# Two conditioned layers: bidirectional delta-rule mixing, then a gated pooling MLP

A Trainium2 kernel in Tile, and a series of changes to it. Each change is traced through the code, then its result is given.

The kernel streams weights through `wchunk`, which splits each fp32 chunk into a high part H and a remainder L, so that three matmuls replace one fp32 product. Phase 1 projects keys and values, turns the gate rows into per-token columns (eg, ke, egl, beta, ngc, xb), and spills K and V to DRAM. Phase 2 runs four groups of four heads: it builds decay-weighted matrices U and aT from PSUM products, inverts the triangular blocks, and walks the chunks in two directions. Output projections, a second normalisation and a gated MLP follow, while `ada_step` computes the conditioning columns in small units between weight chunks. Tiles rotate through the slots of their tags, and the framework orders writers and readers by the dependencies it records.

## The inputs

The reference program's inputs, by name, type and shape:

~~~text
x: float32 [1, 256, 2048]
c: float32 [1, 2048]
ctx: float32 [1, 256, 2048]
c_ctx: float32 [2048]
ada_w: float32 [2, 2048, 6144]
ada_b: float32 [2, 6144]
norm_w: float32 [2, 2048]
e_w_in: float32 [1, 2048, 16448]
e_conv_qkv: float32 [1, 3, 6144]
e_a_log: float32 [1, 2, 16]
e_dt_bias: float32 [1, 2, 16]
e_head_norm: float32 [1, 128]
e_conv_b: float32 [1, 3, 2048]
e_w_out: float32 [1, 4096, 2048]
o_w_in: float32 [1, 2048, 10240]
o_ln_w: float32 [1, 2048]
o_ln_b: float32 [1, 2048]
o_w_s: float32 [1, 16, 128, 128]
o_b_s: float32 [1, 16, 128]
o_pool_w: float32 [1, 4, 512, 512]
o_pool_scale: float32 [1, 2048]
o_w_out: float32 [1, 4096, 2048]
final_norm_w: float32 [2048]
~~~

## The kernel

This version passes the check below. Parts that the changes do not touch are left out, as marked.

~~~python
from contextlib import ExitStack
import numpy as np
import concourse.bass as bass
import concourse.tile as tile
from concourse import mybir
from concourse._compat import with_exitstack
F32 = mybir.dt.float32
BF16 = mybir.dt.bfloat16
F32R = mybir.dt.float32r
I32 = mybir.dt.int32
AF = mybir.ActivationFunctionType
ALU = mybir.AluOpType
PSUM = bass.MemoryType.PSUM
P = 128
D = 2048
KT = 16
NB = (4, 3, 2)
SLOTS = (3, 2)
HEAD = 3
KV = (0, 1, 2)
EPS = 1e-6
NH = 16
ORDER = ((2, 3, 0, 1), (3, 2, 1, 0))
FCUT = (0, 3, 7, 12, 16)
TAIL = (5, 6)
HP = 1
FINK = 2
RATE = (2.5, 0.6, 1.2, 0.4)
LP = (0.5, 0.5, 0.4, 0.2)
CHUNKS = (1, 2, 4, 4, 5)
RADII = (1, 2, 4, 8)
def _blk(w, cols):
    k, n = w.shape
    return np.ascontiguousarray(
        w.reshape(k // P, P, n // cols, cols).transpose(2, 1, 0, 3)
    ).reshape(n // cols, P, (k // P) * cols)
def _col(v):
    return np.ascontiguousarray(v.reshape(-1, P).T)
def _consts():
    i = np.arange(P)
# ... lines 41 to 107 left out
def body(ctx: ExitStack, tc: tile.TileContext, T, dbg=None):
    nc = tc.nc
    dbg = dbg or {}
    V, S, PE, G = nc.vector, nc.scalar, nc.tensor, nc.gpsimd
    dma = nc.sync.dma_start
    qdma = nc.gpsimd.dma_start
    def pool(name, bufs=1, space=None, stack=ctx, side=None):
        kw = {} if space is None else {"space": space}
        if space is None:
            kw["reuse_waits"] = "tile"
        if side is not None:
            kw["side"] = side
        return stack.enter_context(tc.tile_pool(name=name, bufs=bufs, **kw))
    def tap(name, t):
        if name in dbg:
            dma(dbg[name], t)
# ... lines 124 to 130 left out
    cols = const.tile([P, 371], F32, name="cols")
    dma(cols, T["cols"])
    cst = const.tile([P, 578], F32, name="cst")
# ... lines 134 to 139 left out
    hn5 = const.tile([P, 1], F32, name="hn5")
    V.tensor_scalar(hn5, hnorm, 0.5, None, ALU.mult)
    def sigmoid(dst, e, src):
        V.tensor_scalar(dst, src, 0.0, None, ALU.is_ge)
        V.tensor_scalar(e, src, -1.0, None, ALU.mult)
        V.tensor_tensor(e, e, src, ALU.min)
        S.activation(e, e, AF.Exp)
        V.tensor_tensor(dst, dst, e, ALU.max)
        V.tensor_scalar(e, e, 1.0, None, ALU.add)
        V.reciprocal(e, e)
        V.tensor_tensor(dst, dst, e, ALU.mult)
    cs = const.tile([P, KT, 2], F32, name="cs")
    csf = cs.rearrange("p a b -> p (a b)")
    cse = const.tile([P, 2 * KT], F32, name="cse")
# ... lines 154 to 158 left out
    identr = const.tile([P, P], F32R, name="identr")
    mneg = const.tile([P, 2, P], F32R, name="mneg")
    selr = const.tile([P, 64], F32R, name="selr")
# ... lines 162 to 168 left out
    def wchunk(src, nk, rp=None, hp=None, lp=None, sz=1024, HL=None):
        if extra[0] and hp is None:
            extra[1] += 1
            rp, hp, lp = extra[0][extra[1] % len(extra[0])]
        raw = (rp or wrawp).tile([P, sz], F32, name="raw", tag="raw")
        dma(raw, src)
        H = HL[0] if HL else (hp or whp).tile([P, sz], F32R, name="H", tag="H")
        S.copy(H, raw)
        L = HL[1] if HL else (lp or wlp).tile([P, sz], F32R, name="L", tag="L")
        tick[3] += LP[tick[2]]
        if tick[3] >= 1.0:
            tick[3] -= 1.0
            G.tensor_tensor(L, raw, H, ALU.subtract)
        else:
            V.tensor_tensor(L, raw, H, ALU.subtract)
        tick[1] += tick[0]
        while tick[1] >= 1.0:
            tick[1] -= 1.0
            if tick[2] != 2 or ada_n[0] <= 12 * KT + FINK:
                ada_step()
        return [t.rearrange("p (k c) -> p k c", k=nk) for t in (H, L)]
    def proj(src, cols, acts, outs, shared, kts=KT):
        nk = 1024 // cols
        for c in range(kts // nk):
            H, L = wchunk(src[:, c * 1024:(c + 1) * 1024], nk)
            for kk in range(nk):
                k = c * nk + kk
                for n, o in enumerate(outs):
                    st = k == 0 and n % shared == 0
                    sp = k == kts - 1
                    wH, wL = (t[:, kk, n * P:(n + 1) * P] for t in (H, L))
                    m = len(acts)
                    for i, (w, t) in enumerate(((wH, 0), (wH, 1), (wL, 0))):
                        for e, a in enumerate(acts):
                            PE.matmul(o[:, e * 256:(e + 1) * 256] if m > 1 else o, w, a[t][:, k, :],
                                      start=st and i == 0 and e == 0, stop=sp and i == 2, skip_group_check=True)
    def projT_n(w, act, n, o, first, last, kks=(0, 1)):
        t = slice(n * P, (n + 1) * P)
        for c, H, L in w:
            for kk in kks:
                xH, xL = act(2 * c + kk)
                st, sp = first and c == w[0][0] and kk == kks[0], last and c == w[-1][0] and kk == kks[-1]
                PE.matmul(o, xH[:, t], H[:, kk, :], start=st, stop=False, skip_group_check=True)
                PE.matmul(o, xH[:, t], L[:, kk, :], start=False, stop=False, skip_group_check=True)
                PE.matmul(o, xL[:, t], H[:, kk, :], start=False, stop=sp, skip_group_check=True)
    def projT(src, act, outs, order, begin=True, end=True, tail=0, slots=()):
        order = list(order)
        groups = [[c] for c in order[:len(order) - tail]] + ([order[len(order) - tail:]] if tail else [])
        for group in groups:
            w = [(c, *wchunk(src[:, c * 1024:(c + 1) * 1024], 2, HL=slots[i] if len(group) > 1 and i < len(slots) else None))
                 for i, c in enumerate(group)]
            ends = (begin and group[0] == order[0], end and group[-1] == order[-1])
            if len(group) == 1:
                for kk in range(2):
                    for n, o in enumerate(outs):
                        projT_n(w, act, n, o, ends[0] and kk == 0, ends[1] and kk == 1, (kk,))
            else:
                for n, o in enumerate(outs):
                    projT_n(w, act, n, o, *ends)
    adap = pool("ada")
    modc = const.tile([P, 64], F32, name="modc")
    mod1 = modc[:, 16:48]
    segs = [(T["ada0g"], 0, 0, 0), (T["ada1"], 0, 16, None), (T["ada1"], D, 32, None), (T["ada1"], 2 * D, 48, 1)]
    araw, aacc, ada_n = {}, {}, [0]
    def ada_load(u):
        w, col = segs[u // 64][:2]
        k, col = u % KT, col + u // KT % 4 * 512
        araw[u] = adap.tile([P, 512], F32, name="araw", tag="araw", bufs=2)
        dma(araw[u], w[k * P:(k + 1) * P, col:col + 512])
    def ada_acc(u):
        k, raw = u % KT, araw.pop(u)
        if k == 0:
            aacc[u // KT] = adap.tile([P, 512], F32, name="acc", tag="acc", bufs=2)
            V.tensor_scalar(aacc[u // KT], raw, cs[:, 0, 0:1], None, ALU.mult)
        else:
            V.scalar_tensor_tensor(aacc[u // KT], raw, cs[:, k, 0:1], aacc[u // KT], ALU.mult, ALU.add)
    def ada_fin(s):
        out0, gate = segs[s // 4][2:]
        t = gp.tile([P, 132], F32, name="adc", tag="g")
        for n in range(4):
            PE.matmul(t[32 * n:32 * n + 32, 0:P], ones[:, 0:32], aacc[s][:, n * P:(n + 1) * P], start=True, stop=True)
        ts = adap.tile([P, P], F32, name="ads", tag="ads")
        S.copy(ts, t[:, 0:P])
        t = t[:, P:132]
        PE.matmul(t, ts, sel4, start=True, stop=True)
        c4 = out0 + 4 * (s % 4)
        V.tensor_tensor(modc[:, c4:c4 + 4], t, adabc[:, c4:c4 + 4], ALU.add)
        if gate is not None and s % 4 == 3:
            t = gp.tile([P, P], F32, name="adr", tag="g")
            PE.transpose(t[0:KT], modc[:, out0:out0 + KT], ident)
            r = adap.tile([KT, P], F32, name="arow", tag="ads")
            S.copy(r, t[0:KT])
            dma(rowd[gate].rearrange("(a b) -> a b", a=KT), r)
    ADA_N = 256 + 1 + FINK
    def ada_step(n=1):
        for _ in range(max(0, min(n, ADA_N - ada_n[0]))):
            u = ada_n[0]
            if u < 256:
                ada_load(u)
            if 1 <= u <= 256:
                ada_acc(u - 1)
            f = u - KT - FINK
            if f >= 0 and f % KT == 0:
                ada_fin(f // KT)
            ada_n[0] += 1
    hx_stack = ExitStack()
    hxp = pool("hx", stack=hx_stack, side="right")
    hxH = hxp.tile([P, KT, 256], F32R, name="hxH")
    hxL = hxp.tile([P, KT, 256], F32R, name="hxL")
    eg, ke, egl, beta, ngc, xb = (const.tile([P, 2, 4, NH], F32, name=n)
                                  for n in ("eg", "ke", "egl", "beta", "ngc", "xb"))
    gHL = const.tile([P, 512], F32R, name="gHL")
    nbr2 = const.tile([P, 2, 4, NH], F32, name="nbr2")
    nzs = const.tile([P, 2, 4, NH], F32, name="nzs")
    ksq = const.tile([P, 4, NH], F32, name="ksq")
    kr2 = const.tile([P, 4, NH], F32, name="kr2")
    yo = const.tile([P, 4, 256], F32, name="yo")
    nrs = const.tile([P, 4, NH], F32, name="nrs")
    conv5 = const.tile([P, 48, 3], F32, name="conv5")
    V.tensor_scalar(conv5, convq.rearrange("p (a b) -> p a b", a=48), 0.5, None, ALU.mult)
    convb_v = convb.rearrange("p (a b) -> p a b", a=16)
    def rsqrt(dst, src):
        n = src.free_size()
        t = rsp.tile([P, 16], F32, name="rst", tag="rst")[:, 0:n]
        y = rsp.tile([P, 16], F32, name="rsy", tag="rsy")[:, 0:n]
        if len(src.shape) == 3:
            t, y = (i.rearrange("p (a b) -> p a b", a=src.shape[1]) for i in (t, y))
        V.tensor_scalar(y.bitcast(I32), src.bitcast(I32), -0.5, float(0x5F3759DF), ALU.mult, ALU.add)
        for i in range(3):
            V.tensor_tensor(t, y, y, ALU.mult)
            V.scalar_tensor_tensor(t, t, -0.5, src, ALU.mult, ALU.mult)
            V.scalar_tensor_tensor(dst if i == 2 else y, t, 1.5, y, ALU.add, ALU.mult)
    def rstd_of(dst, ssq, n):
        V.tensor_scalar(ssq, ssq, 1.0 / n, EPS, ALU.mult, ALU.add)
        rsqrt(dst, ssq)
    def split(dstH, dstL, src):
        S.copy(dstH, src)
        V.tensor_tensor(dstL, src, dstH, ALU.subtract)
    def conv_rows(t, src, w, ctxlen):
        tx = t[:, 0:256].rearrange("p (r w) -> p r w", w=64)
        sx = src[:, 0:256].rearrange("p (r w) -> p r w", w=64)
        V.scalar_tensor_tensor(tx[:, :, 1:], sx[:, :, :-1], w[:, 0:1], tx[:, :, 1:], ALU.mult, ALU.add)
        V.scalar_tensor_tensor(tx[:, :, :-1], sx[:, :, 1:], w[:, 2:3], tx[:, :, :-1], ALU.mult, ALU.add)
        if ctxlen:
            V.scalar_tensor_tensor(t[:, 257:512], src[:, 256:511], w[:, 0:1], t[:, 257:512], ALU.mult, ALU.add)
            V.scalar_tensor_tensor(t[:, 256:511], src[:, 257:512], w[:, 2:3], t[:, 256:511], ALU.mult, ALU.add)
    def conv_silu(cp, dst, src, w, n):
        t = cp.tile([P, n], F32, name="ct", tag="ct")
        S.activation(t, src, AF.Copy, scale=w[:, 1:2])
        conv_rows(t, src, w, n == 512)
        th = cp.tile([P, n], F32, name="cth", tag="cth")
        S.activation(th, t, AF.Tanh)
        V.scalar_tensor_tensor(dst, th, 1.0, t, ALU.add, ALU.mult)
    with ExitStack() as ph1:
        hcp = pool("hc", stack=ph1)
        hcH = hcp.tile([P, KT, 256], F32R, name="hcH")
        hcL = hcp.tile([P, KT, 256], F32R, name="hcL")
        accp = pool("acc", stack=ph1)
        with ExitStack() as ph0:
            tp = pool("tok", stack=ph0)
            tw = pool("tokw", 2, stack=ph0)
            cs32 = tp.tile([P, KT, 32], F32, name="cs32")
            V.memset(cs32, 0.0)
            S.copy(cs32[:, :, 0:2], cs)
            k0r, k0p, k0l = pool("k0r", 3, stack=ph0), pool("k0", 2, stack=ph0), pool("k0l", 2, stack=ph0)
            acc = [accp.tile([P, 2, 512], F32, name="kacc", tag=f"kacc{b}") for b in range(6)]
            def ada_cols(j):
                m = gp.tile([P, 264], F32, name="adm", tag="g")
                for c in range(4):
                    raw = wrawp.tile([P, 1024], F32, name="raw", tag="raw")
                    dma(raw, T["ada0"][j][:, c * 1024:(c + 1) * 1024])
                    for kk in range(4):
                        PE.matmul(m[32 * kk:32 * kk + 32, 0:256], cs32[:, 4 * c + kk, :],
                                  raw[:, kk * 256:(kk + 1) * 256], start=c == 0, stop=c == 3, skip_group_check=True)
                ms = tw.tile([P, 256], F32, name="adms", tag="adms")
                V.tensor_copy(ms, m[:, 0:256])
                m2 = m[:, 256:260].rearrange("p (a b) -> p a b", a=2)
                for s in range(2):
                    PE.matmul(m2[:, s, :], ms[:, s * P:(s + 1) * P], cst[:, 576:578], start=True, stop=True)
                V.tensor_scalar(mods[:, 0, j, :], m2[:, 0, :], adab0[:, j:j + 1], None, ALU.add)
                V.tensor_scalar(mods[:, 1, j, :], m2[:, 1, :], b1[:, j:j + 1], normw[:, j:j + 1], ALU.add, ALU.mult)
            mods = tp.tile([P, 2, KT, 2], F32, name="mods")
            b1 = tp.tile([P, KT], F32, name="b1")
            V.tensor_scalar(b1, adab0[:, KT:2 * KT], 1.0, None, ALU.add)
            toks = []
            def load_consts():
                dma(cst, T["consts"][:, 0:578])
                S.copy(identr, ident)
                t = adap.tile([P, 512], F32, name="mn", tag="araw", bufs=2)[:, 0:256]
                dma(t, T["consts"][:, 578:834])
                S.copy(mneg, t.rearrange("p (a b) -> p a b", a=2))
                S.copy(selr, cst[:, 512:576])
            ssq = tp.tile([P, 4], F32, name="ssq")
            rst = tp.tile([P, 4], F32, name="rst")
            def load_tok(s):
                for n in (2 * s, 2 * s + 1):
                    t = tp.tile([P, D], F32, name=f"tok{n}")
                    dma(t, T[("x", "ctx")[s]][n % 2])
                    toks.append(t)
            def norm_tok(s):
                for n in (2 * s, 2 * s + 1):
                    junk = accp.tile([P, 2, 512], F32, name="junk", tag="kacc5")
# ... lines 371 to 378 left out
            def h_cols(j, srcs=(0, 1)):
                tr = gp.tile([P, 4, P], F32, name="trp", tag="g")
                for s in srcs:
                    aH, aL = ((hxH, hxL), (hcH, hcL))[s]
                    for n in (2 * s, 2 * s + 1):
                        PE.transpose(tr[:, n, :], toks[n][:, j * P:(j + 1) * P], ident)
                    hf = adap.tile([P, 512], F32, name="hf", tag="araw", bufs=2)[:, 0:256]
                    S.activation(hf, tr[:, 2 * s:2 * s + 2, :].rearrange("p a b -> p (a b)"), AF.Identity,
                                 scale=mods[:, 1, j, s:s + 1], bias=mods[:, 0, j, s:s + 1])
                    split(aH[:, j, :], aL[:, j, :], hf)
            def k_load(e, j):
                return [t[:, 0] for t in wchunk(T["wset"][e, j], 1, rp=k0r, hp=k0p, lp=k0l, sz=768)]
            def k_part(w, j, ps, first, last, srcs):
                for n in range(6):
                    wH, wL = (t[:, n * P:(n + 1) * P] for t in w)
                    for i, (w_, t) in enumerate(((wH, 0), (wH, 1), (wL, 0))):
                        for q in srcs:
                            a = ((hxH, hxL), (hcH, hcL))[q]
                            PE.matmul(ps[n][:, q * 256:(q + 1) * 256], w_, a[t][:, j, :],
                                      start=first and i == 0 and q == 0, stop=last and i == 2, skip_group_check=True)
            ssh = tp.tile([P, 4, 2], F32, name="ssh")
            load_tok(0)
# ... lines 401 to 408 left out
            for c, n in enumerate(CHUNKS):
                for e in range(2):
                    pp = [pj.tile([P, 2, 512], F32, name="pj", tag="pj") for _ in range(2)]
                    pg = [gp.tile([P, 512], F32, name="pg", tag="g") for _ in range(2)]
# ... lines 413 to 434 left out
        def row(name):
            return ap.tile([64, 512], F32, name=name)
        def ab_proj():
                nonlocal ab
                wab = ap.tile([P, KT, 64], F32, name="wab")
                dma(wab, T["wab"].rearrange("p (k c) -> p k c", k=KT))
                wHL = ap.tile([P, KT, P], F32R, name="wHL")
                split(wHL[:, :, 0:64], wHL[:, :, 64:128], wab)
                abp = gp.tile([P, 512], F32, name="abps", tag="g")
                for k in range(KT):
                    for t in range(2):
                        for e, a in enumerate(((hxH, hxL), (hcH, hcL))):
                            PE.matmul(abp[:, 256 * e:256 * e + 256], wHL[:, k, :], a[t][:, k, :],
                                      start=k == 0 and t == 0 and e == 0, stop=k == KT - 1 and t == 1,
                                      skip_group_check=True)
                ab, abl = row("ab"), row("a_")
                S.copy(abl, abp[64:128])
                V.tensor_tensor(ab, abp[0:64], abl, ALU.add)
        def ab_rows():
# ... lines 454 to 469 left out
                ea = ap.tile([64, 1], F32, name="ea")
# ... lines 471 to 475 left out
                off = ap.tile([64, 8, 4], F32, name="off")
# ... lines 477 to 491 left out
                gl = ap.tile([64, 4, 2], F32, name="gl")
                glf = gl.rearrange("p c s -> p (c s)")
                V.tensor_copy(glf[D0], c4[D0, :, 3, 15])
                V.tensor_copy(glf[D1], c4[D1, :, 0, 0])
                S.copy(gHL[0:64], gc)
                V.tensor_tensor(gHL[64:128], gc, gHL[0:64], ALU.subtract)
                def v4(t):
                    return t.rearrange("p (c s k) -> p c s k", c=4, s=2)
                w, ng, xr, er, kr, lr, br = (row(n) for n in ("w_", "ng", "xr", "er", "kr", "lr", "br"))
                V.tensor_scalar(ng, gc, -1.0, None, ALU.mult)
                V.tensor_tensor(w.rearrange("p (s k) -> p s k", s=8), glf.unsqueeze(2).to_broadcast([64, 8, 64]),
                                gc.rearrange("p (s k) -> p s k", s=8), ALU.subtract)
                V.tensor_copy(xr, ng)
                V.tensor_copy(er, gc)
                V.tensor_copy(kr, w)
                for d, dp in enumerate((D0, D1)):
                    fi, se = d, 1 - d
                    V.tensor_copy(v4(xr)[dp, :, fi, :], v4(w)[dp, :, fi, :])
# ... lines 510 to 515 left out
                for t in (er, kr, lr):
                    S.activation(t, t, AF.Exp)
                sigmoid(br, u, ab)
                for src, dst, o in ((er, eg, 0), (kr, ke, 0), (lr, egl, 0), (br, beta, 16), (ng, ngc, 0), (xr, xb, 0)):
                    t = gp.tile([P, 4, 2, 32], F32, name="rt", tag="g")
# ... lines 521 to 524 left out
        cp = pool("cv", 2, stack=ph1)
        ab_proj()
        def finish(b, ps):
            grp, kv, half = b // 4, b // 2 % 2, b % 2
            for n in range(2):
                h = grp * 4 + half * 2 + n
                w = conv5[:, 16 + 16 * kv + h, :]
                ft = cp.tile([P, 512], F32, name="kvT", tag="kvT")
                conv_silu(cp, ft, ps[:, n, :], w, 512)
                tr = gp.tile([P, 4, P], F32, name="kvp", tag="g")
                for m in range(4):
                    PE.transpose(tr[:, m, :], ft[:, m * P:(m + 1) * P], ident)
                tk = cp.tile([P, 4, P], F32, name="kvt", tag="kvt")
                if kv == 0:
                    dma(ktd[h], ft)
                    S.copy(tk, tr)
                    jk = cp.tile([P, P], F32, name="jk", tag="jk")
                    for m in range(4):
                        S.activation(jk, tk[:, m, :], AF.Square, accum_out=ksq[:, m, h:h + 1])
                    dma(kkd[h], tk.rearrange("p a b -> p (a b)"))
                else:
                    V.tensor_tensor(tk, tr, nrs[:, :, h:h + 1].to_broadcast([P, 4, P]), ALU.mult)
                    dma(vvd[h], tk.rearrange("p a b -> p (a b)"))
            if b % 4 == 1:
                hs = slice(grp * 4, grp * 4 + 4)
                V.tensor_scalar(kr2[:, :, hs], ksq[:, :, hs], EPS, None, ALU.add)
                rsqrt(nrs[:, :, hs], kr2[:, :, hs])
                V.scalar_tensor_tensor(nrs[:, :, hs], nrs[:, :, hs], -1.0, kr2[:, :, hs], ALU.mult, ALU.mult)
                V.reciprocal(kr2[:, :, hs], kr2[:, :, hs])
        early = [0, 1, 4, 5, 8, 9]
        for step, b in enumerate((12, 13, 2, 3, 6, 7, 10, 11, 14, 15)):
            if step == 3:
                tick[0], tick[2] = RATE[0], 0
            ps = pj.tile([P, 2, 512], F32, name="pj", tag="pj")
            proj(T["wkv"][b // 4, b // 2 % 2, b % 2], 256, [(hxH, hxL), (hcH, hcL)], [ps[:, 0, :], ps[:, 1, :]], 1)
# ... lines 560 to 564 left out
        extra[0] = []
    x1d = tc.dram_tile([2, P, D], F32, name="x1d")
    sq4 = const.tile([P, 2, 4], F32, name="sq4")
    rst1 = const.tile([P, 2], F32, name="rst1")
    rsq1 = const.tile([P, 2], F32, name="rsq1")
    def out_proj(wsrc, act, lay, xt, tmpp, pss, parts, tail, post, slots=()):
        for cb in range(4):
            cs_ = slice(cb * 512, (cb + 1) * 512)
            tl = tail if cb == 3 else 0
            if cb < len(pss):
                ps = [pss[cb][:, 0, :], pss[cb][:, 1, :]]
                projT(wsrc[cb], act, ps, parts[1], begin=False, tail=tl)
            else:
                if cb == 3:
                    ps = [gp.tile([P, 512], F32, name="pg", tag="g") for _ in range(2)]
                else:
                    ps = pj.tile([P, 2, 512], F32, name="pj", tag="pj")
                    ps = [ps[:, 0, :], ps[:, 1, :]]
                projT(wsrc[cb], act, ps, parts[0] + parts[1], tail=tl, slots=slots)
            gt = tmpp.tile([P, 512], F32, name="gts", tag="gts")
            dma(gt, rowd[lay:lay + 1, cs_].partition_broadcast(P))
            if cb == 0:
                for n in range(2):
                    dma(xt[n], (T["x"] if lay == 0 else x1d)[n])
            for n in range(2):
                t = tmpp.tile([P, 512], F32, name="opt", tag="opt")
                V.tensor_tensor(t, ps[n], gt, ALU.mult)
                V.tensor_tensor(xt[n][:, cs_], xt[n][:, cs_], t, ALU.add)
                S.activation(t, xt[n][:, cs_], AF.Square, accum_out=sq4[:, n, cb:cb + 1])
                post(cb, n)
    def load_y(H, L, g0, n, ld=dma):
        for c in range(n):
            t = wrawp.tile([P, 4, 256], F32, name="yld", tag="raw")
            ld(t, ydram[4 * (g0 + c):4 * (g0 + c) + 4].rearrange("k p t -> p k t"))
            c4 = slice(4 * (g0 % 4 + c), 4 * (g0 % 4 + c) + 4)
            split(H[:, c4, :], L[:, c4, :], t)
    tick[0], tick[2] = RATE[1], 1
    y_stack = ExitStack()
    with ExitStack() as ph2:
        A2 = pool("ga2", 2, stack=ph2)
        A = pool("ga", stack=ph2)
        I = pool("gi", stack=ph2)
        B = pool("gb", 2, stack=ph2)
        UT = I.tile([P, 2, 16, 64], F32, name="UT")
        V.memset(UT, 0.0)
        for grp in range(4):
            h0 = grp * 4
            hs = slice(h0, h0 + 4)
            KTt = A.tile([P, 4, 512], F32, name="KTt", tag="KTt")
            Kt = A.tile([P, 4, 4, P], F32, name="Kt", tag="Kt")
            Vn = A.tile([P, 4, 4, P], F32, name="Vn", tag="Vn")
            def kv_load(i):
                t, d = ((KTt, ktd), (Kt.rearrange("p h a b -> p h (a b)"), kkd),
                        (Vn.rearrange("p h a b -> p h (a b)"), vvd))[i]
                qdma(t, d[hs].rearrange("h p t -> p h t"))
# ... lines 620 to 622 left out
            QT = A2.tile([P, 4, 256], F32, name="QT", tag="QT")
            rqs = A2.tile([P, 2, 4], F32, name="rqs", tag="rqs")
            ps = pj.tile([P, 4, 256], F32, name="pj", tag="pj")
# ... lines 626 to 631 left out
            qs = [B.tile([P, 2, 256], F32, name="qs", tag="Es") for _ in range(2)]
            for e in range(2):
                S.activation(qs[e], QT[:, 2 * e:2 * e + 2, :], AF.Square)
            rt = gp.tile([P, 264], F32, name="rq", tag="g")
            for n in range(4):
                PE.matmul(rt[32 * n:32 * n + 32, 0:256], ones[:, 0:32], qs[n // 2][:, n % 2, :], start=True, stop=True)
            rs = B.tile([P, 256], F32, name="rs", tag="qs")
# ... lines 639 to 642 left out
            qe = A.tile([P, 2, 4], F32, name="qe", tag="qe")
# ... lines 644 to 646 left out
            za = A2.tile([P, 4, 256], F32, name="za", tag="za")
            ps = pj.tile([P, 4, 256], F32, name="pj", tag="pj")
# ... lines 649 to 654 left out
            with (tc.high_priority() if HP else ExitStack()):
# ... lines 656 to 658 left out
                aT = A.tile([P, 2, 2, 4, P], F32, name="aT", tag="aT")
                U = A.tile([P, 2, 4, 4, P], F32, name="U", tag="U")
                for h in range(4):
                    Gm = gp.tile([P, 4, P], F32, name="G", tag="g")
# ... lines 663 to 665 left out
                    Q = gp.tile([P, 2, P], F32, name="Q", tag="g")
# ... lines 667 to 669 left out
                    for d in range(2):
                        hd = h0 + h
                        E = gp.tile([P, 4, P], F32, name="E", tag="g")
                        r0 = 32 * d + hd
                        PE.matmul(E, selr[:, r0:r0 + 1].to_broadcast([P, P]),
                                  gHL.rearrange("p (c k) -> p c k", c=4), start=True, stop=False)
                        PE.matmul(E, identr, mneg[:, d:d + 1, :].to_broadcast([P, 4, P]), start=False, stop=True)
                        Es = B.tile([P, 4, P], F32, name="Es", tag="Es")
                        fi, se = slice(64 * d, 64 * d + 64), slice(64 - 64 * d, 128 - 64 * d)
                        for ch in range(4):
                            S.activation(Es[:, ch, fi], E[:, ch, fi], AF.Exp, bias=ngc[:, d, ch, hd:hd + 1])
                            S.activation(Es[:, ch, se], E[:, ch, se], AF.Exp, bias=xb[:, d, ch, hd:hd + 1])
                        for ch in range(4):
                            S.activation(Es[:, ch, :], Es[:, ch, :], AF.Copy, scale=nbr2[:, d, ch, hd:hd + 1])
                        V.tensor_tensor(U[:, d, :, h], Gm, Es, ALU.mult)
                        V.tensor_tensor(aT[:, d, :, h], Q, Es[:, 0:2], ALU.mult)
                Dg = I.tile([P, 32, 32], F32, name="Dg", tag="Dg")
                for d in range(2):
                    for b in range(4):
                        q = 32 * (2 * d + b // 2)
                        src = U[32 * b:32 * b + 32, d, :, :, 32 * b:32 * b + 32].rearrange("p c h i -> p (c h) i")
                        dst = Dg[q:q + 32, :, 16 * (b % 2):16 * (b % 2) + 16].rearrange("p s l -> p l s")
                        if b % 2:
                            S.copy(dst, src)
                        else:
                            V.tensor_copy(dst, src)
                LB = I.tile([P, 32, 32], F32, name="LB", tag="LB")
                V.transpose(LB[0:64], Dg[0:64])
                V.transpose(LB[64:128].rearrange("p a c -> p c a"), Dg[64:128])
                tmp = I.tile([P, 256], F32, name="ltmp", tag="ltmp")
# ... lines 700 to 706 left out
                DU = I.tile([P, 32, 32], F32, name="DU", tag="Dg")
                DT = I.tile([P, 32, 32], F32, name="DT", tag="DT")
# ... lines 709 to 726 left out
                PT = gp.tile([P, 16, 32], F32, name="PT", tag="g")
# ... lines 728 to 730 left out
                PTs = I.tile([P, 16, 32], F32, name="PTs", tag="LB")
                S.copy(PTs[:, 0:8, :], PT[:, 0:8, :])
                V.tensor_copy(PTs[:, 8:16, :], PT[:, 8:16, :])
                XT = gp.tile([P, 16, 32], F32, name="XT", tag="g")
# ... lines 735 to 738 left out
                X = gp.tile([P, 16, 32], F32, name="X", tag="g")
# ... lines 740 to 751 left out
                PTq = I.tile([P, 16, 64], F32, name="PTq", tag="DT")
                for e in range(2):
                    es = slice(8 * e, 8 * e + 8)
                    t = gp.tile([P, 8, 64], F32, name="P6", tag="g")
# ... lines 756 to 762 left out
                for e in range(2):
                    es = slice(8 * e, 8 * e + 8)
                    t = gp.tile([P, 8, 64], F32, name="X6", tag="g")
                    for i in range(8):
                        for d, (a, b) in enumerate(((lo, hi), (hi, lo))):
                            PE.matmul(t[a, i, :], PTq[b, 8 * e + i, :], Uv[b, d, 8 * e + i, b], start=True, stop=True)
                    S.copy(Uv[lo, 0, es, hi], t[lo])
                    V.tensor_copy(Uv[hi, 1, es, lo], t[hi])
                if grp == 0:
                    tap("U", U.rearrange("p d c h i -> p (d c h i)"))
                St = A.tile([P, 2, 4, P], F32, name="St", tag="St")
                oacc = [A.tile([P, 4, P], F32, name=f"oacc{c}", tag=f"oacc{c}") for c in range(2)]
                seen = set()
                for s in range(4):
                    for d in range(2):
                        ch = ORDER[d][s]
                        ct = slice(ch * P, (ch + 1) * P)
                        if s > 0:
                            kS = gp.tile([P, 4, P], F32, name="kS", tag="g")
                            for h in range(4):
                                PE.matmul(kS[:, h, :], KTt[:, h, ct], St[:, d, h, :], start=True, stop=True)
                            r = A.tile([P, 4, P], F32, name="r", tag=f"r{d}")
# ... lines 785 to 787 left out
                            if ch < 2:
                                QS = gp.tile([P, 4, P], F32, name="QS", tag="g")
                                for h in range(4):
                                    PE.matmul(QS[:, h, :], QT[:, h, ct], St[:, d, h, :], start=True, stop=True)
                                for h in range(4):
# ... lines 793 to 795 left out
                                    else:
                                        V.scalar_tensor_tensor(oacc[ch][:, h, :], QS[:, h, :], sc, oacc[ch][:, h, :],
                                                               ALU.mult, ALU.add)
                                seen.add(ch)
                        z = gp.tile([P, 4, P], F32, name="z", tag="g")
                        for h in range(4):
                            rh = r[:, h, :] if s > 0 else Vn[:, h, ch, :]
                            PE.matmul(z[:, h, :], U[:, d, ch, h, :], rh, start=True, stop=True)
                        if s < 3:
                            zk = A.tile([P, 4, P], F32, name="zk", tag=f"zk{d}")
                            for h in range(4):
                                S.activation(zk[:, h, :], z[:, h, :], AF.Copy, scale=nzs[:, d, ch, h0 + h:h0 + h + 1])
                        if ch < 2:
                            zs = A.tile([P, 4, P], F32, name="zs", tag=f"r{d}")
                            S.copy(zs, z)
                        if s < 3:
                            Sp = gp.tile([P, 4, P], F32, name="Sp", tag="g")
# ... lines 813 to 821 left out
                        if ch < 2:
                            az = gp.tile([P, 4, P], F32, name="az", tag="g")
# ... lines 824 to 828 left out
                ssq = A.tile([P, 2, 4], F32, name="oss", tag="oss")
                fac = A.tile([P, 2, 4], F32, name="fac", tag="fac")
                on = [A.tile([P, 4, P], F32, name="on", tag=f"r{c}") for c in range(2)]
# ... lines 832 to 837 left out
                for c in range(2):
                    V.tensor_tensor(on[c], oacc[c], fac[:, c].unsqueeze(2).to_broadcast([P, 4, P]), ALU.mult)
                    oT = gp.tile([P, 4, P], F32, name="oT", tag="g")
# ... lines 841 to 847 left out
            for j in range(FCUT[grp], FCUT[grp + 1]):
                ps = pj.tile([P, 4, 256], F32, name="pj", tag="pj")
                proj(T["wbb"][j], 512, [(hxH, hxL)], [ps[:, n, :] for n in range(4)], 2)
                cg = B.tile([P, 256], F32, name="cg", tag="ct")
                S.copy(cg, ps[:, 1, :])
                V.tensor_tensor(cg, cg, ps[:, 2, :], ALU.mult)
                t = B.tile([P, 256], F32, name="cbt", tag="cth")
# ... lines 855 to 858 left out
                th = B.tile([P, 256], F32, name="zb", tag="qs")
                S.activation(th, ps[:, 3, :], AF.Tanh, scale=0.5)
                V.scalar_tensor_tensor(th, th, 1.0, ps[:, 3, :], ALU.add, ALU.mult)
                yb = B.tile([P, 256], F32, name="yb", tag="yb")
                V.scalar_tensor_tensor(yb, th, 0.5, t, ALU.mult, ALU.mult)
                dma(ydram[16 + j], yb)
        hx_stack.close()
        ybp = pool("ybp", stack=y_stack, side="right")
        ybH = ybp.tile([P, 16, 256], F32R, name="ybH")
        ybL = ybp.tile([P, 16, 256], F32R, name="ybL")
        def yact(k):
            aH, aL = (yaH, yaL) if k < 16 else (ybH, ybL)
            return aH[:, k % 16, :], aL[:, k % 16, :]
        def out_part(order, begin=False):
            for cb in range(2):
                projT(T["wout0"][cb], yact, [pss[cb][:, 0, :], pss[cb][:, 1, :]], order, begin=begin, end=False)
        pss = [pj.tile([P, 2, 512], F32, name="pj", tag="pj") for _ in range(2)]
        with tc.high_priority():
            load_y(ybH, ybL, 4, 3)
        out_part(range(8, 14), True)
        load_y(ybH, ybL, 7, 1, qdma)
        out_part((14, 15))
    yap = pool("yap", stack=y_stack, side="right")
    yaH = yap.tile([P, 16, 256], F32R, name="yaH")
    yaL = yap.tile([P, 16, 256], F32R, name="yaL")
    load_y(yaH, yaL, 0, 3)
    out_part(range(6))
    split(yaH[:, 12:16, :], yaL[:, 12:16, :], yo)
    yb_part = list(range(8, 16)) + list(range(6))
    tick[0], tick[2] = RATE[2], 2
    def row_rstd(n):
        r = rst1[:, n:n + 1]
        V.reduce_sum(r, sq4[:, n, :], mybir.AxisListType.X)
        V.tensor_scalar(rsq1[:, n:n + 1], r, 1.0 / D, EPS, ALU.mult, ALU.add)
        rsqrt(r, rsq1[:, n:n + 1])
    H1 = pool("h1")
    hH = H1.tile([P, KT, 256], F32R, name="h1H")
    hL = H1.tile([P, KT, 256], F32R, name="h1L")
    Wo = pool("wo", 2)
    A1 = H1.tile([P, KT], F32, name="A1")
    with ExitStack() as ph3:
        x1p = pool("x1p", stack=ph3)
        xw = pool("xw", 2, stack=ph3)
        xh, xl = pool("xh", 2, stack=ph3), pool("xl", 2, stack=ph3)
        x1 = [x1p.tile([P, D], F32, name=f"x1_{n}") for n in range(2)]
        extra[0] = [(None, None, None), (None, xh, xl)]
        def post0(cb, n, now=False):
            if cb < 3 or now:
                dma(x1d[n][:, cb * 512:(cb + 1) * 512], x1[n][:, cb * 512:(cb + 1) * 512])
        slots = [tuple(t[:, 4 * i:4 * i + 4, :].rearrange("p k t -> p (k t)") for t in (hH, hL)) for i in SLOTS]
        out_proj(T["wout0"], yact, 0, x1, Wo, pss, (yb_part, [6, 7]), TAIL[0], post0, slots)
        extra[0] = []
        y_stack.close()
        ada_step(12 * KT + FINK + 1 - ada_n[0])
        V.tensor_scalar(A1, mod1[:, KT:2 * KT], 1.0, None, ALU.add)
        V.tensor_tensor(A1, A1, normw[:, KT:2 * KT], ALU.mult)
        def h1_rows(n):
            ts = slice(n * P, (n + 1) * P)
            dg = xw.tile([P, P], F32, name="dg", tag="dg")
            V.tensor_scalar(dg, ident, rst1[:, n:n + 1], None, ALU.mult)
            for g in range(4):
                tr = gp.tile([P, 4, P], F32, name="tr1", tag="g")
                hf = xw.tile([P, 4, P], F32, name="hf1", tag="hf1")
                for i in range(4):
                    PE.matmul(tr[:, i, :], x1[n][:, 512 * g + P * i:512 * g + P * (i + 1)], dg, start=True, stop=True)
                for i in range(4):
                    j = 4 * g + i
                    sc, sh = A1[:, j:j + 1], mod1[:, j:j + 1]
                    if i % 2:
                        V.tensor_scalar(hf[:, i, :], tr[:, i, :], sc, sh, ALU.mult, ALU.add)
                    else:
                        S.activation(hf[:, i, :], tr[:, i, :], AF.Identity, scale=sc, bias=sh)
                split(hH[:, 4 * g:4 * g + 4, ts], hL[:, 4 * g:4 * g + 4, ts], hf)
        def hact(k):
            return hH[:, k, :], hL[:, k, :]
        vps = pj.tile([P, 2, 512], F32, name="pj", tag="pj")
        extra[0] = [(None, None, None), (None, xh, xl)]
        head = [(c, *wchunk(T["wv1"][0][:, c * 1024:(c + 1) * 1024], 2)) for c in range(HEAD)]
        extra[0] = []
        for n in range(2):
            post0(3, n, True)
        for n in range(2):
            row_rstd(n)
            h1_rows(n)
            projT_n(head, hact, n, vps[:, n, :], True, False)
    tick[0], tick[2] = RATE[3], 3
    Wk = pool("wk1", 2)
    C1 = pool("c1")
    Y1 = pool("y1")
    yH = Y1.tile([P, 32, 256], F32R, name="y1H")
    yL = Y1.tile([P, 32, 256], F32R, name="y1L")
    v = [C1.tile([P, D], F32, name=f"v{n}", tag=f"v{n}") for n in range(2)]
    vs = C1.tile([P, 2, 4], F32, name="vs")
    for cb in range(4):
        ps = pj.tile([P, 2, 512], F32, name="pj", tag="pj") if cb else vps
# ... lines 954 to 957 left out
    def silu_to(dst, src, n=256):
        S.activation(dst, src, AF.Tanh, scale=0.5)
        V.scalar_tensor_tensor(dst, dst, 1.0, src, ALU.add, ALU.mult)
    for g in range(4):
        r = RADII[g]
        ps = pj.tile([P, 4, 256], F32, name="pj", tag="pj")
# ... lines 964 to 966 left out
        W_ = 64 + 2 * r
        for n in range(4):
            pd = Wk.tile([P, 4, W_], F32, name="pd", tag="pd")
# ... lines 970 to 973 left out
            while width * 2 <= 2 * r:
                nw = W_ - 2 * width + 1
                nx = Wk.tile([P, 4, W_], F32, name="pn", tag="pn")
                V.tensor_tensor(nx[:, :, 0:nw], cur[:, :, 0:nw], cur[:, :, width:width + nw], ALU.add)
                cur, width = nx, width * 2
            sm = Wk.tile([P, 4, 64], F32, name="sm", tag="sm")
# ... lines 980 to 983 left out
        ps = pj.tile([P, 4, 256], F32, name="pj", tag="pj")
# ... lines 985 to 987 left out
        ps = pj.tile([P, 4, 256], F32, name="pj", tag="pj")
        proj(T["poolw"][g], 512, [(dH, dL)], [ps[:, n, :] for n in range(4)], 2, kts=4)
        ps5 = Wk.tile([P, 4], F32, name="ps5", tag="ps5")
# ... lines 991 to 994 left out
    nmu = C1.tile([P, 2], F32, name="nmu")
    V.reduce_sum(nmu, vs, mybir.AxisListType.X)
    V.tensor_scalar(nmu, nmu, -1.0 / D, None, ALU.mult)
    vv = C1.tile([P, 2], F32, name="vv")
    vr = C1.tile([P, 2], F32, name="vr")
    vs2 = C1.tile([P, 2, 4], F32, name="vs2")
    for n in range(2):
        for e in range(4):
            es = slice(e * 512, (e + 1) * 512)
            jk = Wo.tile([P, 512], F32, name="vjk", tag="opt")
# ... lines 1005 to 1007 left out
    for e in range(4):
        es = slice(e * 512, (e + 1) * 512)
        lnw = Wk.tile([P, 512], F32, name="lnw", tag="lnw", bufs=1)
        qdma(lnw, T["lnw"][:, es].partition_broadcast(P))
        lnb = Wk.tile([P, 512], F32, name="lnb", tag="lnb", bufs=1)
# ... lines 1013 to 1018 left out
    for blk in range(8):
        ps = pj.tile([P, 4, 256], F32, name="pj", tag="pj")
        proj(T["wuz"][blk], 512, [(hH, hL)], [ps[:, n, :] for n in range(4)], 2)
        wsT = Wk.tile([P, 2, P], F32, name="wsT", tag="wsT")
        qdma(wsT.rearrange("p g q -> p (g q)"), T["wsT"][:, blk * 256:(blk + 1) * 256])
        bsb = Wk.tile([P, 2, P], F32, name="bsb", tag="bsb")
        qdma(bsb.rearrange("p g q -> p (g q)"), T["bs"][:, blk * 256:(blk + 1) * 256].partition_broadcast(P))
        for n in range(2):
            gi = 2 * blk + n
            sp = gp.tile([P, 2, P], F32, name="sp", tag="g")
            for c in range(2):
                PE.matmul(sp[:, c, :], v[c][:, gi * P:(gi + 1) * P], wsT[:, n, :], start=True, stop=True)
            st = Wk.tile([P, 2, P], F32, name="st", tag="st")
            V.tensor_tensor(st, sp, bsb[:, n:n + 1, :].to_broadcast([P, 2, P]), ALU.add)
            st = st.rearrange("p a b -> p (a b)")
            ug = Wk.tile([P, 256], F32, name="ug", tag="ug")
            S.activation(ug, ps[:, n, :], AF.Gelu_apprx_tanh)
            zg = Wk.tile([P, 256], F32, name="zg", tag="zg")
# ... lines 1037 to 1040 left out
    x2 = [C1.tile([P, D], F32, name=f"x2_{n}", tag=f"v{n}") for n in range(2)]
    fws = []
    for e in range(4):
        if e < 2:
            fw = Wk.tile([P, 512], F32, name="fw", tag=("lnw", "lnb")[e], bufs=1)
# ... lines 1046 to 1049 left out
    def post1(cb, n):
        if cb < 3:
            es = slice(cb * 512, (cb + 1) * 512)
            G.tensor_tensor(x2[n][:, es], x2[n][:, es], fws[cb], ALU.mult)
            return
        row_rstd(n)
        r = rst1[:, n:n + 1]
        for e in (3, 0, 1, 2):
            xe = x2[n][:, e * 512:(e + 1) * 512]
            if e == 3:
                V.scalar_tensor_tensor(xe, xe, r, fws[3], ALU.mult, ALU.mult)
            elif e == 1:
                V.tensor_scalar(xe, xe, r, None, ALU.mult)
            else:
                S.activation(xe, xe, AF.Copy, scale=r)
            dma(T["out"][n][:, e * 512:(e + 1) * 512], xe)
    slots = [tuple(t.rearrange("p k t -> p (k t)")[:, 1024 * i:1024 * (i + 1)] for t in (hH, hL)) for i in range(4)]
    out_proj(T["wout1"], lambda k: (yH[:, k, :], yL[:, k, :]), 1, x2, Wo, [], (list(range(8, 16)), list(range(8))),
             TAIL[1], post1, slots)
def build(arrays, dbg_shapes=None):
    import concourse.bacc as bacc
    nc = bacc.Bacc("TRN2", target_bir_lowering=False, num_devices=1)
    T = {}
    for name, a in arrays.items():
        T[name] = nc.dram_tensor(f"in_{name}", a.shape, mybir.dt.from_np(a.dtype), kind="ExternalInput").ap()
    T["out"] = nc.dram_tensor("out_0", (2, P, D), F32, kind="ExternalOutput").ap()
    dbg = {}
    for name, s in (dbg_shapes or {}).items():
        dbg[name] = nc.dram_tensor(f"dbg_{name}", s, F32, kind="ExternalOutput").ap()
    with tile.TileContext(nc, schedule_with_timeline_sim=True) as tc:
        body(tc, T, dbg)
    return nc
def kernel(**inputs):
    from concourse.bass_utils import run_bass_kernel_spmd
    arrays = layout(inputs)
    nc = build(arrays)
    r = run_bass_kernel_spmd(nc, [{f"in_{k}": v for k, v in arrays.items()}], core_ids=[0])
    return r.results[0]["out_0"].reshape(1, 256, D)
~~~

## The check

Each version is built for the chip and then run in the instruction-level simulator with its race detector on. The run must end, and the outputs must be finite and agree with the reference within bounds. A version can fail by a data race (a PSUM bank conflict among them), a semaphore race, a deadlock, NaN or inf, wrong values, a read of memory that it has not written, or a refusal by the build. The simulator fills memory that was never written with NaN and refuses most reads of bytes that still belong to an earlier tile. Tile gives a tile its slot at its first write; tiles of one tag take their slots in the order in which the code first writes them, while other ready work may be reordered; a deadlock over slots is found when the kernel is built.

## Change 1, to the kernel above

~~~diff
--- before.py
+++ after.py
@@ -522,6 +522,13 @@
                         PE.transpose(t[:, n].rearrange("p a b -> p (a b)"), src[:, n * P:(n + 1) * P], ident[0:64, 0:64])
                     for d in range(2):
                         V.tensor_copy(dst[:, d], t[:, :, d, o:o + NH])
+        def log_scale():
+            for d in range(2):
+                V.tensor_scalar(nbr2[:, d], beta[:, d], 1e-30, None, ALU.max)
+                V.tensor_tensor(nbr2[:, d], nbr2[:, d], kr2, ALU.mult)
+            S.activation(nbr2, nbr2, AF.Ln)
+            V.tensor_tensor(ngc, ngc, nbr2, ALU.add)
+            V.tensor_tensor(xb, xb, nbr2, ALU.add)
         cp = pool("cv", 2, stack=ph1)
         ab_proj()
         def finish(b, ps):
@@ -562,6 +569,7 @@
             finish(b, ps)
             if step == 6:
                 ab_rows()
+                log_scale()
         extra[0] = []
     x1d = tc.dram_tile([2, P, D], F32, name="x1d")
     sq4 = const.tile([P, 2, 4], F32, name="sq4")
~~~

The change adds log_scale, called after ab_rows at step 6, which writes the logarithm of beta times kr2 into nbr2 and adds it to ngc and xb. Two things are to be checked: whether the factor of beta and kr2 enters Es exactly once across the Exp biases and the Copy scaled by nbr2, and whether kr2 is final for all heads when log_scale reads it.

In the kernel, Es is formed in two steps. The Exp lines take `bias=ngc[:, d, ch, hd:hd + 1]` and `bias=xb[:, d, ch, hd:hd + 1]`, and `S.activation(Es[:, ch, :], Es[:, ch, :], AF.Copy, scale=nbr2[:, d, ch, hd:hd + 1])` then multiplies by nbr2. That product is the one U and aT need.

`log_scale` adds ln(max(beta, 1e-30) * kr2) to both biases, so every Exp now returns the decay times beta * kr2. The Copy still follows. If nbr2 still holds what `log_scale` left, the Copy multiplies by a logarithm. If the kernel's own factor has been written over it, beta * kr2 comes on top of that factor. Either way each row of Es carries a wrong token-dependent scale into U and aT.

kr2 is closed in `finish` for b = 1, 5, 9 and 13. Block 13 is step 1, and blocks 2, 6 and 10, finished by step 6, read the nrs of the other three groups, so kr2 is final. The inputs are good; the scale is wrong.

Verdict: it gives wrong values.

Result: the version gave wrong values.

~~~text
output 0 (1, 256, 2048): relative error 5.881e-01 (under 2e-2 is asked for); farthest at (0, 84, 1650): 20.6357364654541 for -38.386356353759766
~~~

## Change 2, to the kernel above

~~~diff
--- before.py
+++ after.py
@@ -680,9 +680,11 @@
                             S.activation(Es[:, ch, fi], E[:, ch, fi], AF.Exp, bias=ngc[:, d, ch, hd:hd + 1])
                             S.activation(Es[:, ch, se], E[:, ch, se], AF.Exp, bias=xb[:, d, ch, hd:hd + 1])
                         for ch in range(4):
-                            S.activation(Es[:, ch, :], Es[:, ch, :], AF.Copy, scale=nbr2[:, d, ch, hd:hd + 1])
-                        V.tensor_tensor(U[:, d, :, h], Gm, Es, ALU.mult)
-                        V.tensor_tensor(aT[:, d, :, h], Q, Es[:, 0:2], ALU.mult)
+                            sc = nbr2[:, d, ch, hd:hd + 1]
+                            V.scalar_tensor_tensor(U[:, d, ch, h], Gm[:, ch, :], sc, Es[:, ch, :], ALU.mult, ALU.mult)
+                            if ch < 2:
+                                V.scalar_tensor_tensor(aT[:, d, ch, h], Q[:, ch, :], sc, Es[:, ch, :],
+                                                       ALU.mult, ALU.mult)
                 Dg = I.tile([P, 32, 32], F32, name="Dg", tag="Dg")
                 for d in range(2):
                     for b in range(4):
~~~

The change drops the four Copy activations that scale Es by nbr2 and applies that scale inside per-chunk scalar_tensor_tensor instructions writing U and aT. Two things are to be checked: whether each new instruction takes at most one tensor input from PSUM, and whether the loop writes every chunk of U and aT once, with its own nbr2 column and matching slices of Gm, Q and Es.

Gm and Q are tiles of gp holding matmul results in PSUM; Es comes from pool B and nbr2 from const, both in SBUF. Each `V.scalar_tensor_tensor` therefore reads one PSUM tensor, one SBUF tensor and the [P, 1] pointer scalar `sc`. The Trainium skill's PSUM page allows a VectorE instruction one tensor input from PSUM and does not count pointer scalars. All operands start at partition 0, and U and aT lie in SBUF, so the form is legal.

Per h and d the loop runs ch = 0 to 3. It writes `U[:, d, ch, h]` four times and `aT[:, d, ch, h]` for ch = 0 and 1. Over 4 heads and 2 directions that is 32 slices of U, whose shape holds 2 x 4 x 4, and 16 of aT, whose shape holds 2 x 2 x 4.

Each instruction pairs `Gm[:, ch, :]` or `Q[:, ch, :]` with `Es[:, ch, :]` and the nbr2 column of the same d, ch and hd. The removed Copy scaled Es by that column; now Gm or Q is scaled by it before Es multiplies. The three factors are the same, up to rounding.

Verdict: it passes the check.

Result: the version passed the check.

## Change 3, on top of change 2

This one passes the check and is taken as given; later changes start from it.

~~~diff
--- before.py
+++ after.py
@@ -14,7 +14,7 @@
 P = 128
 D = 2048
 KT = 16
-NB = (4, 3, 2)
+NB = (4, 4, 4)
 SLOTS = (3, 2)
 HEAD = 3
 KV = (0, 1, 2)
@@ -24,9 +24,10 @@
 FCUT = (0, 3, 7, 12, 16)
 TAIL = (5, 6)
 HP = 1
+LA = 4
 FINK = 2
 RATE = (2.5, 0.6, 1.2, 0.4)
-LP = (0.5, 0.5, 0.4, 0.2)
+LP = (0.0, 0.0, 0.0, 0.0)
 CHUNKS = (1, 2, 4, 4, 5)
 RADII = (1, 2, 4, 8)
 def _blk(w, cols):
@@ -184,7 +185,7 @@
         tick[1] += tick[0]
         while tick[1] >= 1.0:
             tick[1] -= 1.0
-            if tick[2] != 2 or ada_n[0] <= 12 * KT + FINK:
+            if tick[2] != 2 or ada_n[0] < 12 * KT + FINK + LA:
                 ada_step()
         return [t.rearrange("p (k c) -> p k c", k=nk) for t in (H, L)]
     def proj(src, cols, acts, outs, shared, kts=KT):
@@ -233,7 +234,7 @@
     def ada_load(u):
         w, col = segs[u // 64][:2]
         k, col = u % KT, col + u // KT % 4 * 512
-        araw[u] = adap.tile([P, 512], F32, name="araw", tag="araw", bufs=2)
+        araw[u] = adap.tile([P, 512], F32, name="araw", tag="araw", bufs=LA)
         dma(araw[u], w[k * P:(k + 1) * P, col:col + 512])
     def ada_acc(u):
         k, raw = u % KT, araw.pop(u)
@@ -259,15 +260,15 @@
             r = adap.tile([KT, P], F32, name="arow", tag="ads")
             S.copy(r, t[0:KT])
             dma(rowd[gate].rearrange("(a b) -> a b", a=KT), r)
-    ADA_N = 256 + 1 + FINK
+    ADA_N = 256 + LA + FINK
     def ada_step(n=1):
         for _ in range(max(0, min(n, ADA_N - ada_n[0]))):
             u = ada_n[0]
             if u < 256:
                 ada_load(u)
-            if 1 <= u <= 256:
-                ada_acc(u - 1)
-            f = u - KT - FINK
+            if LA <= u < 256 + LA:
+                ada_acc(u - LA)
+            f = u - KT - FINK - LA + 1
             if f >= 0 and f % KT == 0:
                 ada_fin(f // KT)
             ada_n[0] += 1
@@ -330,7 +331,7 @@
             cs32 = tp.tile([P, KT, 32], F32, name="cs32")
             V.memset(cs32, 0.0)
             S.copy(cs32[:, :, 0:2], cs)
-            k0r, k0p, k0l = pool("k0r", 3, stack=ph0), pool("k0", 2, stack=ph0), pool("k0l", 2, stack=ph0)
+            k0r = pool("k0r", 3, stack=ph0)
             acc = [accp.tile([P, 2, 512], F32, name="kacc", tag=f"kacc{b}") for b in range(6)]
             def ada_cols(j):
                 m = gp.tile([P, 264], F32, name="adm", tag="g")
@@ -354,7 +355,7 @@
             def load_consts():
                 dma(cst, T["consts"][:, 0:578])
                 S.copy(identr, ident)
-                t = adap.tile([P, 512], F32, name="mn", tag="araw", bufs=2)[:, 0:256]
+                t = adap.tile([P, 512], F32, name="mn", tag="araw", bufs=LA)[:, 0:256]
                 dma(t, T["consts"][:, 578:834])
                 S.copy(mneg, t.rearrange("p (a b) -> p a b", a=2))
                 S.copy(selr, cst[:, 512:576])
@@ -382,12 +383,12 @@
                     aH, aL = ((hxH, hxL), (hcH, hcL))[s]
                     for n in (2 * s, 2 * s + 1):
                         PE.transpose(tr[:, n, :], toks[n][:, j * P:(j + 1) * P], ident)
-                    hf = adap.tile([P, 512], F32, name="hf", tag="araw", bufs=2)[:, 0:256]
+                    hf = adap.tile([P, 512], F32, name="hf", tag="araw", bufs=LA)[:, 0:256]
                     S.activation(hf, tr[:, 2 * s:2 * s + 2, :].rearrange("p a b -> p (a b)"), AF.Identity,
                                  scale=mods[:, 1, j, s:s + 1], bias=mods[:, 0, j, s:s + 1])
                     split(aH[:, j, :], aL[:, j, :], hf)
             def k_load(e, j):
-                return [t[:, 0] for t in wchunk(T["wset"][e, j], 1, rp=k0r, hp=k0p, lp=k0l, sz=768)]
+                return [t[:, 0] for t in wchunk(T["wset"][e, j], 1, rp=k0r, hp=whp, lp=wlp, sz=768)]
             def k_part(w, j, ps, first, last, srcs):
                 for n in range(6):
                     wH, wL = (t[:, n * P:(n + 1) * P] for t in w)
@@ -497,7 +498,7 @@
                 V.tensor_tensor(gHL[64:128], gc, gHL[0:64], ALU.subtract)
                 def v4(t):
                     return t.rearrange("p (c s k) -> p c s k", c=4, s=2)
-                w, ng, xr, er, kr, lr, br = (row(n) for n in ("w_", "ng", "xr", "er", "kr", "lr", "br"))
+                w, ng, xr, er, kr, lr, br = (row(n) for n in ("w_", "ng", "xr", "er", "kr", "y_", "q_"))
                 V.tensor_scalar(ng, gc, -1.0, None, ALU.mult)
                 V.tensor_tensor(w.rearrange("p (s k) -> p s k", s=8), glf.unsqueeze(2).to_broadcast([64, 8, 64]),
                                 gc.rearrange("p (s k) -> p s k", s=8), ALU.subtract)
@@ -772,8 +773,10 @@
                     V.tensor_copy(Uv[hi, 1, es, lo], t[hi])
                 if grp == 0:
                     tap("U", U.rearrange("p d c h i -> p (d c h i)"))
-                St = A.tile([P, 2, 4, P], F32, name="St", tag="St")
-                oacc = [A.tile([P, 4, P], F32, name=f"oacc{c}", tag=f"oacc{c}") for c in range(2)]
+                St = I.tile([P, 2, 4, P], F32, name="St", tag="LB")
+                oac2 = I.tile([P, 2, 4, P], F32, name="oacc", tag="DT")
+                oacc = [oac2[:, c] for c in range(2)]
+                zk2 = I.tile([P, 2, 4, P], F32, name="zk", tag="Dg")
                 seen = set()
                 for s in range(4):
                     for d in range(2):
@@ -804,7 +807,7 @@
                             rh = r[:, h, :] if s > 0 else Vn[:, h, ch, :]
                             PE.matmul(z[:, h, :], U[:, d, ch, h, :], rh, start=True, stop=True)
                         if s < 3:
-                            zk = A.tile([P, 4, P], F32, name="zk", tag=f"zk{d}")
+                            zk = zk2[:, d]
                             for h in range(4):
                                 S.activation(zk[:, h, :], z[:, h, :], AF.Copy, scale=nzs[:, d, ch, h0 + h:h0 + h + 1])
                         if ch < 2:
@@ -911,7 +914,7 @@
         out_proj(T["wout0"], yact, 0, x1, Wo, pss, (yb_part, [6, 7]), TAIL[0], post0, slots)
         extra[0] = []
         y_stack.close()
-        ada_step(12 * KT + FINK + 1 - ada_n[0])
+        ada_step(12 * KT + FINK + LA - ada_n[0])
         V.tensor_scalar(A1, mod1[:, KT:2 * KT], 1.0, None, ALU.add)
         V.tensor_tensor(A1, A1, normw[:, KT:2 * KT], ALU.mult)
         def h1_rows(n):
@@ -1070,7 +1073,7 @@
              TAIL[1], post1, slots)
 def build(arrays, dbg_shapes=None):
     import concourse.bacc as bacc
-    nc = bacc.Bacc("TRN2", target_bir_lowering=False, num_devices=1)
+    nc = bacc.Bacc("TRN2", target_bir_lowering=False, num_devices=1, dynamic_dma_scratch_size=4096)
     T = {}
     for name, a in arrays.items():
         T[name] = nc.dram_tensor(f"in_{name}", a.shape, mybir.dt.from_np(a.dtype), kind="ExternalInput").ap()
~~~

## Change 4, on top of change 3

~~~diff
--- before.py
+++ after.py
@@ -568,31 +568,35 @@
     sq4 = const.tile([P, 2, 4], F32, name="sq4")
     rst1 = const.tile([P, 2], F32, name="rst1")
     rsq1 = const.tile([P, 2], F32, name="rsq1")
-    def out_proj(wsrc, act, lay, xt, tmpp, pss, parts, tail, post, slots=()):
-        for cb in range(4):
+    def out_proj(wsrc, act, lay, xt, tmpp, pss, parts, tail, post, slots=(), cbs=(0, 1, 2, 3), part=None):
+        for pos, cb in enumerate(cbs):
             cs_ = slice(cb * 512, (cb + 1) * 512)
-            tl = tail if cb == 3 else 0
-            if cb < len(pss):
-                ps = [pss[cb][:, 0, :], pss[cb][:, 1, :]]
+            tl = tail if pos == 3 else 0
+            if pos < len(pss):
+                ps = [pss[pos][:, 0, :], pss[pos][:, 1, :]]
                 projT(wsrc[cb], act, ps, parts[1], begin=False, tail=tl)
             else:
-                if cb == 3:
+                if pos == 3:
                     ps = [gp.tile([P, 512], F32, name="pg", tag="g") for _ in range(2)]
                 else:
                     ps = pj.tile([P, 2, 512], F32, name="pj", tag="pj")
                     ps = [ps[:, 0, :], ps[:, 1, :]]
-                projT(wsrc[cb], act, ps, parts[0] + parts[1], tail=tl, slots=slots)
+                projT(wsrc[cb], act, ps, parts[0], tail=tl, slots=slots)
             gt = tmpp.tile([P, 512], F32, name="gts", tag="gts")
             dma(gt, rowd[lay:lay + 1, cs_].partition_broadcast(P))
-            if cb == 0:
+            if pos == 0:
                 for n in range(2):
                     dma(xt[n], (T["x"] if lay == 0 else x1d)[n])
             for n in range(2):
+                if part is not None and pos >= len(pss):
+                    pt = part[:, pos - len(pss), n]
+                    V.tensor_tensor(pt, pt, gt, ALU.mult)
+                    V.tensor_tensor(xt[n][:, cs_], xt[n][:, cs_], pt, ALU.add)
                 t = tmpp.tile([P, 512], F32, name="opt", tag="opt")
                 V.tensor_tensor(t, ps[n], gt, ALU.mult)
                 V.tensor_tensor(xt[n][:, cs_], xt[n][:, cs_], t, ALU.add)
                 S.activation(t, xt[n][:, cs_], AF.Square, accum_out=sq4[:, n, cb:cb + 1])
-                post(cb, n)
+                post(pos, cb, n)
     def load_y(H, L, g0, n, ld=dma):
         for c in range(n):
             t = wrawp.tile([P, 4, 256], F32, name="yld", tag="raw")
@@ -874,22 +878,27 @@
         def yact(k):
             aH, aL = (yaH, yaL) if k < 16 else (ybH, ybL)
             return aH[:, k % 16, :], aL[:, k % 16, :]
-        def out_part(order, begin=False):
-            for cb in range(2):
-                projT(T["wout0"][cb], yact, [pss[cb][:, 0, :], pss[cb][:, 1, :]], order, begin=begin, end=False)
+        partp = pool("part", stack=y_stack, side="right")
+        part = partp.tile([P, 2, 2, 512], F32, name="part")
+        def out_part(cbs, pss, order, begin=False, end=False):
+            for cb, ps in zip(cbs, pss):
+                projT(T["wout0"][cb], yact, [ps[:, 0, :], ps[:, 1, :]], order, begin=begin, end=end)
         pss = [pj.tile([P, 2, 512], F32, name="pj", tag="pj") for _ in range(2)]
         with tc.high_priority():
             load_y(ybH, ybL, 4, 3)
-        out_part(range(8, 14), True)
+        out_part((0, 1), pss, range(8, 14), True)
         load_y(ybH, ybL, 7, 1, qdma)
-        out_part((14, 15))
+        out_part((0, 1), pss, (14, 15), end=True)
+        for i in range(2):
+            S.copy(part[:, i], pss[i])
+        pss = [pj.tile([P, 2, 512], F32, name="pj", tag="pj") for _ in range(2)]
+        out_part((2, 3), pss, range(8, 16), True)
     yap = pool("yap", stack=y_stack, side="right")
     yaH = yap.tile([P, 16, 256], F32R, name="yaH")
     yaL = yap.tile([P, 16, 256], F32R, name="yaL")
     load_y(yaH, yaL, 0, 3)
-    out_part(range(6))
+    out_part((2, 3), pss, range(6))
     split(yaH[:, 12:16, :], yaL[:, 12:16, :], yo)
-    yb_part = list(range(8, 16)) + list(range(6))
     tick[0], tick[2] = RATE[2], 2
     def row_rstd(n):
         r = rst1[:, n:n + 1]
@@ -904,14 +913,14 @@
     with ExitStack() as ph3:
         x1p = pool("x1p", stack=ph3)
         xw = pool("xw", 2, stack=ph3)
-        xh, xl = pool("xh", 2, stack=ph3), pool("xl", 2, stack=ph3)
+        xh, xl = pool("xh", 1, stack=ph3), pool("xl", 1, stack=ph3)
         x1 = [x1p.tile([P, D], F32, name=f"x1_{n}") for n in range(2)]
         extra[0] = [(None, None, None), (None, xh, xl)]
-        def post0(cb, n, now=False):
-            if cb < 3 or now:
+        def post0(pos, cb, n, now=False):
+            if pos < 3 or now:
                 dma(x1d[n][:, cb * 512:(cb + 1) * 512], x1[n][:, cb * 512:(cb + 1) * 512])
         slots = [tuple(t[:, 4 * i:4 * i + 4, :].rearrange("p k t -> p (k t)") for t in (hH, hL)) for i in SLOTS]
-        out_proj(T["wout0"], yact, 0, x1, Wo, pss, (yb_part, [6, 7]), TAIL[0], post0, slots)
+        out_proj(T["wout0"], yact, 0, x1, Wo, pss, (list(range(8)), [6, 7]), TAIL[0], post0, slots, (2, 3, 0, 1), part)
         extra[0] = []
         y_stack.close()
         ada_step(12 * KT + FINK + LA - ada_n[0])
@@ -941,7 +950,7 @@
         head = [(c, *wchunk(T["wv1"][0][:, c * 1024:(c + 1) * 1024], 2)) for c in range(HEAD)]
         extra[0] = []
         for n in range(2):
-            post0(3, n, True)
+            post0(3, 1, n, True)
         for n in range(2):
             row_rstd(n)
             h1_rows(n)
@@ -1052,7 +1061,7 @@
             fw = yo.rearrange("p a b -> p (a b)")[:, (e - 2) * 512:(e - 1) * 512]
         qdma(fw, T["fnw"][:, e * 512:(e + 1) * 512].partition_broadcast(P))
         fws.append(fw)
-    def post1(cb, n):
+    def post1(pos, cb, n):
         if cb < 3:
             es = slice(cb * 512, (cb + 1) * 512)
             G.tensor_tensor(x2[n][:, es], x2[n][:, es], fws[cb], ALU.mult)
@@ -1069,7 +1078,7 @@
                 S.activation(xe, xe, AF.Copy, scale=r)
             dma(T["out"][n][:, e * 512:(e + 1) * 512], xe)
     slots = [tuple(t.rearrange("p k t -> p (k t)")[:, 1024 * i:1024 * (i + 1)] for t in (hH, hL)) for i in range(4)]
-    out_proj(T["wout1"], lambda k: (yH[:, k, :], yL[:, k, :]), 1, x2, Wo, [], (list(range(8, 16)), list(range(8))),
+    out_proj(T["wout1"], lambda k: (yH[:, k, :], yL[:, k, :]), 1, x2, Wo, [], (list(range(8, 16)) + list(range(8)), []),
              TAIL[1], post1, slots)
 def build(arrays, dbg_shapes=None):
     import concourse.bacc as bacc
~~~

The change keeps half-sums of output blocks 0 and 1 in part, runs out_proj in the order 2, 3, 0, 1, and cuts xh and xl to one slot. Two things are to be checked: whether the tail group and head can hold their weight tiles with single xh and xl slots without a cyclic wait, and whether each wout0 block sums all sixteen chunks exactly once.

`extra[0] = [(None, None, None), (None, xh, xl)]` makes successive `wchunk` calls alternate between whp and xh. Counted calls in the printed lines before head come in an even number: 2 + 2 + 8 + 8 = 20 in `out_proj`. From an even count the tail's three pool chunks take whp, xh, whp, and head's three take xh, whp, xh. From an odd count the triples swap, and the tail has the same n-outer loop.

xh has one slot. Chunk 2's `S.copy(H, raw)` waits for chunk 0's H. That tile's last readers are its matmuls in the n = 1 call of `projT_n(head, hact, n, vps[:, n, :], True, False)`. They stand behind the n = 0 call in the code, and likely stay behind it in the schedule. The n = 0 call ends on chunk 2, which needs the waiting H: two live tiles, one slot, and the circle closes.

The sums are sound: blocks 0 and 1 take 8–15 into part, then 0–7; blocks 2 and 3 take 8–15, 0–5, then 6 and 7.

Verdict: it deadlocks.

Result: the version deadlocked.

~~~text
DeadlockException: Deadlock detected!
Tile H_17065 (needed by I-17066, InstTensorCopy from kernel.py::177) is waiting for a slot of tag 'H' (without tag= or offset=, a tile's tag is its name) of pool 'xh' (bufs=1); all of that tag's slots are held by H_17053.
Tile H_17312 (needed by I-17313, InstTensorCopy from kernel.py::177) is waiting for a slot of tag 'H' (without tag= or offset=, a tile's tag is its name) of pool 'wh' (bufs=4); all of that tag's slots are held by H_17059, H_17255, H_17273, H_17291.
Tile raw_17371 (needed by I-17372, InstDMACopy from kernel.py::175) is waiting for a slot of tag 'raw' (without tag= or offset=, a tile's tag is its name) of pool 'wraw' (bufs=4); all of that tag's slots are held by raw_17063, raw_17310, raw_17328, raw_17353.
[cut]
~~~

## Change 5, on top of change 3

~~~diff
--- before.py
+++ after.py
@@ -266,9 +266,9 @@
             u = ada_n[0]
             if u < 256:
                 ada_load(u)
-            if LA <= u < 256 + LA:
-                ada_acc(u - LA)
-            f = u - KT - FINK - LA + 1
+            if 1 <= u <= 256:
+                ada_acc(u - 1)
+            f = u - KT - FINK
             if f >= 0 and f % KT == 0:
                 ada_fin(f // KT)
             ada_n[0] += 1
@@ -331,7 +331,7 @@
             cs32 = tp.tile([P, KT, 32], F32, name="cs32")
             V.memset(cs32, 0.0)
             S.copy(cs32[:, :, 0:2], cs)
-            k0r = pool("k0r", 3, stack=ph0)
+            k0r, k0p, k0l = pool("k0r", 3, stack=ph0), pool("k0", 2, stack=ph0), pool("k0l", 2, stack=ph0)
             acc = [accp.tile([P, 2, 512], F32, name="kacc", tag=f"kacc{b}") for b in range(6)]
             def ada_cols(j):
                 m = gp.tile([P, 264], F32, name="adm", tag="g")
~~~

The change returns ada_step to accumulating one unit behind the load, with ada_fin timed accordingly, and opens the pools k0p and k0l again. Two things are to be checked: whether every ada_acc and ada_fin still runs once, in order and before modc is read, under the unchanged LA bounds, and whether k0p and k0l, from which k_load takes no tile, leave the SBUF allocation valid.

The calls of `ada_step`, `ADA_N` = 262 and the bound 12 * 16 + 2 + 4 = 198 are untouched, so ada_n advances as in the version it starts from. `if 1 <= u <= 256:` runs `ada_acc` for units 0 to 255, each one step after its load, within the four araw slots. `f = u - KT - FINK` puts `ada_fin(s)` at step 16s + 18, when units up to 16s + 17 (255 at most) are accumulated and its last, 16s + 15, is among them. The final one, s = 15, falls at step 258; steps 259 to 261 do nothing.

Before, `ada_fin(s)` stood at 16s + 21, so each now comes three steps earlier, at the step where the first kernel also had it, and still precedes its readers. For A1, s = 11 falls at step 194, under 198.

`k_load` passes `hp=whp, lp=wlp`, and the version it starts from had no names k0p or k0l for another line to use. A pool's bytes are its tags' slots, sized by the tiles of each tag. Without a tile these two pools have no tag and take no bytes, so the SBUF layout is unchanged.

Verdict: it passes the check.

Result: the version passed the check.
